# Differential attention pipeline: a third exp buffer, weight mixing and later stages one trip later on the PE, scalar and vector engines

A Trainium2 kernel in raw Bass, reviewed for correctness before it was run.

## The reference

~~~python
import math
import jax, jax.numpy as jnp
from jax import lax
import numpy as np
D_MODEL = 1024
BATCH = 1
SEQ = 256
DEPTH = 1
DEC_BATCH = 1
DEC_SEQ = 512
PAST_LEN = 128
GLA_HEADS = 4
GLA_DK = 64
GLA_DV = 128
GLA_GATE_RANK = 16
GLA_TAU = 16.0
GLA_CHUNK = 64
DIFF_HEADS = 4
DIFF_DH = 64
DIFF_DV = 2 * DIFF_DH
Q_BLOCK = 128
ROPE_THETA = 10000.0
N_EXPERTS = 16
EC_FACTOR = 2
D_EXPERT = 2 * D_MODEL
RMS_EPS = 1e-6
GLA_QK = GLA_HEADS * GLA_DK
GLA_V = GLA_HEADS * GLA_DV
DIFF_QK = DIFF_HEADS * 2 * DIFF_DH
DIFF_V = DIFF_HEADS * DIFF_DV
MIX_WIDTH = GLA_V + DIFF_V
IN_SIZES = (GLA_QK, GLA_QK, GLA_V, GLA_V, GLA_GATE_RANK, GLA_GATE_RANK, DIFF_QK, DIFF_QK, DIFF_V)
IN_WIDTH = sum(IN_SIZES)
kernel_name = "hymba_gla_diffattn_ec_moe_encoder"
def rms_norm(x, gain):
    xf = x.astype(jnp.float32)
    y = xf * lax.rsqrt(jnp.mean(xf * xf, axis=-1, keepdims=True) + RMS_EPS)
    return y * gain.astype(jnp.float32)
def lambda_init(layer):
    return 0.8 - 0.6 * math.exp(-0.3 * layer)
def apply_rope(x):
    T, dh = x.shape[1], x.shape[-1]
    inv_freq = jnp.power(ROPE_THETA, -jnp.arange(0, dh, 2, dtype=jnp.float32) / dh)
    ang = jnp.arange(T, dtype=jnp.float32)[:, None] * inv_freq[None, :]
    cos = jnp.cos(ang)[None, :, None, None, :]
    sin = jnp.sin(ang)[None, :, None, None, :]
    x1, x2 = x[..., : dh // 2], x[..., dh // 2:]
    return jnp.concatenate([x1 * cos - x2 * sin, x2 * cos + x1 * sin], axis=-1)
def gla_chunked(q, k, v, log_a, strict):
    B, T, H, DK = q.shape
    DV = v.shape[-1]
    C = GLA_CHUNK
    N = T // C
    def blk(t):
        return t.reshape(B, N, C, H, t.shape[-1]).transpose(0, 3, 1, 2, 4).astype(jnp.float32)
    q, k, v, log_a = blk(q), blk(k), blk(v), blk(log_a)
    b = jnp.cumsum(log_a, axis=3)
    b_mid = b[:, :, :, C // 2 - 1: C // 2, :]
    b_last = b[:, :, :, C - 1: C, :]
    scores = jnp.einsum('bhncd,bhnsd->bhncs', q * jnp.exp(b - b_mid), k * jnp.exp(b_mid - b))
    idx = jnp.arange(C)
    mask = (idx[:, None] > idx[None, :]) if strict else (idx[:, None] >= idx[None, :])
    scores = jnp.where(mask, scores, 0.0)
    o_intra = jnp.einsum('bhncs,bhnse->bhnce', scores, v)
    u = jnp.einsum('bhncd,bhnce->nbhde', k * jnp.exp(b_last - b), v)
    decay = jnp.exp(b_last[:, :, :, 0, :]).transpose(2, 0, 1, 3)
    def step(s, inp):
        d, du = inp
        return d[..., None] * s + du, s
    s0 = jnp.zeros((B, H, DK, DV), jnp.float32)
    _, s_prev = lax.scan(step, s0, (decay, u))
    o_inter = jnp.einsum('bhncd,nbhde->bhnce', q * jnp.exp(b), s_prev)
    o = o_intra + o_inter
    return o.transpose(0, 2, 3, 1, 4).reshape(B, T, H, DV)
def gla_mixer(q, k, v, og, lr_f, lr_b, wg_f, bg_f, wg_b, bg_b, norm_g):
    B, T, _ = q.shape
    q = q.reshape(B, T, GLA_HEADS, GLA_DK).astype(jnp.float32) * (GLA_DK ** -0.5)
    k = k.reshape(B, T, GLA_HEADS, GLA_DK)
    v = v.reshape(B, T, GLA_HEADS, GLA_DV)
    z_f = (lr_f @ wg_f).astype(jnp.float32) + bg_f.astype(jnp.float32)
    z_b = (lr_b @ wg_b).astype(jnp.float32) + bg_b.astype(jnp.float32)
    la_f = (jax.nn.log_sigmoid(z_f) / GLA_TAU).reshape(B, T, GLA_HEADS, GLA_DK)
    la_b = (jax.nn.log_sigmoid(z_b) / GLA_TAU).reshape(B, T, GLA_HEADS, GLA_DK)
    o_f = gla_chunked(q, k, v, la_f, False)
    fl = lambda t: jnp.flip(t, axis=1)
    o_b = fl(gla_chunked(fl(q), fl(k), fl(v), fl(la_b), True))
    o = rms_norm(o_f + o_b, norm_g).reshape(B, T, GLA_V)
    return o * jax.nn.silu(og.astype(jnp.float32))
def diff_attention(q, k, v, qn_g, kn_g, lq1, lk1, lq2, lk2, norm_g, lam_init):
    B, T, _ = q.shape
    q = q.reshape(B, T, DIFF_HEADS, 2, DIFF_DH)
    k = k.reshape(B, T, DIFF_HEADS, 2, DIFF_DH)
    v = v.reshape(B, T, DIFF_HEADS, DIFF_DV).astype(jnp.float32)
    q = apply_rope(rms_norm(q, qn_g)) * (DIFF_DH ** -0.5)
    k = apply_rope(rms_norm(k, kn_g))
    f32 = jnp.float32
    lam = (jnp.exp(jnp.sum(lq1.astype(f32) * lk1.astype(f32)))
           - jnp.exp(jnp.sum(lq2.astype(f32) * lk2.astype(f32))) + lam_init)
    nb = T // Q_BLOCK
    qb = q.reshape(B, nb, Q_BLOCK, DIFF_HEADS, 2, DIFF_DH).transpose(1, 0, 2, 3, 4, 5)
    def block(qblk):
        s = jnp.einsum('bqhmd,bkhmd->bhmqk', qblk, k)
        p = jax.nn.softmax(s, axis=-1)
        w = p[:, :, 0] - lam * p[:, :, 1]
        return jnp.einsum('bhqk,bkhe->bqhe', w, v)
    o = lax.map(block, qb)
    o = o.transpose(1, 0, 2, 3, 4).reshape(B, T, DIFF_HEADS, DIFF_DV)
    o = rms_norm(o, norm_g) * (1.0 - lam_init)
    return o.reshape(B, T, DIFF_V)
def expert_choice_ffn(h, w_router, w_gate, w_up, w_down):
    B, T, D = h.shape
    n = B * T
    cap = max(1, EC_FACTOR * n // N_EXPERTS)
    xt = h.reshape(n, D)
    aff = jax.nn.softmax((xt @ w_router).astype(jnp.float32), axis=-1)
    gates, idx = lax.top_k(aff.T, cap)
    xe = xt[idx]
    a = jnp.einsum('ecd,edf->ecf', xe, w_gate)
    u = jnp.einsum('ecd,edf->ecf', xe, w_up)
    ye = jnp.einsum('ecf,efd->ecd', jax.nn.silu(a) * u, w_down).astype(jnp.float32)
    ye = ye * gates[..., None]
    out = jnp.zeros((n, D), jnp.float32).at[idx.reshape(-1)].add(ye.reshape(-1, D))
    return out.reshape(B, T, D)
def encoder_layer(x, layer, norm1_g, w_in, gla_wg_f, gla_bg_f, gla_wg_b, gla_bg_b, gla_norm_g,
                  qk_norm_q, qk_norm_k, lambda_q1, lambda_k1, lambda_q2, lambda_k2, diff_norm_g,
                  w_out, norm2_g, w_router, w_gate, w_up, w_down):
    dt = x.dtype
    h = rms_norm(x, norm1_g).astype(dt)
    proj = h @ w_in
    offs = [int(o) for o in np.cumsum(IN_SIZES)[:-1]]
    gq, gk, gv, gog, glr_f, glr_b, dq, dk, dv = jnp.split(proj, offs, axis=-1)
    a = gla_mixer(gq, gk, gv, gog, glr_f, glr_b, gla_wg_f, gla_bg_f, gla_wg_b, gla_bg_b, gla_norm_g)
    d = diff_attention(dq, dk, dv, qk_norm_q, qk_norm_k, lambda_q1, lambda_k1, lambda_q2,
                       lambda_k2, diff_norm_g, lambda_init(layer))
    mix = jnp.concatenate([a, d], axis=-1).astype(dt)
    x = x + (mix @ w_out).astype(dt)
    h2 = rms_norm(x, norm2_g).astype(dt)
    x = x + expert_choice_ffn(h2, w_router, w_gate, w_up, w_down).astype(dt)
    return x
def setup_inputs(seed: int = 0) -> dict:
    key = jax.random.key(seed)
    ks = jax.random.split(key, 24)
    f32 = jnp.float32
    nrm = lambda k, shape, scale: jax.random.normal(k, shape, f32) * scale
    gain = lambda k, n: 1.0 + 0.01 * jax.random.normal(k, (DEPTH, n), f32)
    return {
        "x_prompt": jax.random.normal(ks[0], (BATCH, SEQ, D_MODEL), f32),
        "x_sample": jax.random.normal(ks[1], (DEC_BATCH, DEC_SEQ, D_MODEL), f32),
        "norm1_g": gain(ks[2], D_MODEL),
        "w_in": nrm(ks[3], (DEPTH, D_MODEL, IN_WIDTH), D_MODEL ** -0.5),
        "gla_wg_f": nrm(ks[4], (DEPTH, GLA_GATE_RANK, GLA_QK), GLA_GATE_RANK ** -0.5),
        "gla_bg_f": nrm(ks[5], (DEPTH, GLA_QK), 0.1),
        "gla_wg_b": nrm(ks[6], (DEPTH, GLA_GATE_RANK, GLA_QK), GLA_GATE_RANK ** -0.5),
        "gla_bg_b": nrm(ks[7], (DEPTH, GLA_QK), 0.1),
        "gla_norm_g": gain(ks[8], GLA_DV),
        "qk_norm_q": gain(ks[9], DIFF_DH),
        "qk_norm_k": gain(ks[10], DIFF_DH),
        "lambda_q1": nrm(ks[11], (DEPTH, DIFF_DH), 0.1),
        "lambda_k1": nrm(ks[12], (DEPTH, DIFF_DH), 0.1),
        "lambda_q2": nrm(ks[13], (DEPTH, DIFF_DH), 0.1),
        "lambda_k2": nrm(ks[14], (DEPTH, DIFF_DH), 0.1),
        "diff_norm_g": gain(ks[15], DIFF_DV),
        "w_out": nrm(ks[16], (DEPTH, MIX_WIDTH, D_MODEL), MIX_WIDTH ** -0.5),
        "norm2_g": gain(ks[17], D_MODEL),
        "w_router": nrm(ks[18], (DEPTH, D_MODEL, N_EXPERTS), D_MODEL ** -0.5),
        "w_gate": nrm(ks[19], (DEPTH, N_EXPERTS, D_MODEL, D_EXPERT), D_MODEL ** -0.5),
        "w_up": nrm(ks[20], (DEPTH, N_EXPERTS, D_MODEL, D_EXPERT), D_MODEL ** -0.5),
        "w_down": nrm(ks[21], (DEPTH, N_EXPERTS, D_EXPERT, D_MODEL), D_EXPERT ** -0.5),
    }
def reference(x_prompt, x_sample, norm1_g, w_in, gla_wg_f, gla_bg_f, gla_wg_b, gla_bg_b,
              gla_norm_g, qk_norm_q, qk_norm_k, lambda_q1, lambda_k1, lambda_q2, lambda_k2,
              diff_norm_g, w_out, norm2_g, w_router, w_gate, w_up, w_down):
    y_prompt = x_prompt
    y_sample = x_sample
    for l in range(DEPTH):
        lw = (norm1_g[l], w_in[l], gla_wg_f[l], gla_bg_f[l], gla_wg_b[l], gla_bg_b[l],
              gla_norm_g[l], qk_norm_q[l], qk_norm_k[l], lambda_q1[l], lambda_k1[l],
              lambda_q2[l], lambda_k2[l], diff_norm_g[l], w_out[l], norm2_g[l],
              w_router[l], w_gate[l], w_up[l], w_down[l])
        y_prompt = encoder_layer(y_prompt, l, *lw)
        y_sample = encoder_layer(y_sample, l, *lw)
    return (y_prompt, y_sample)
_drawn_inputs = setup_inputs
def setup_inputs(seed=0):
    import zlib
    import numpy as np
    out = dict(_drawn_inputs(seed))
    spreads = {}
    factors = {'norm1_g': 3.751,
     'gla_bg_f': 3.957,
     'gla_bg_b': 3.818,
     'gla_norm_g': 28.106,
     'qk_norm_q': 5.307,
     'qk_norm_k': 6.133,
     'lambda_k2': 2.758,
     'diff_norm_g': 97.638,
     'norm2_g': 17.052}
    for name, (base, spread) in spreads.items():
        noise = np.random.default_rng([zlib.crc32(name.encode()), seed]).standard_normal(out[name].shape)
        drawn = base * np.exp(spread * noise) if base else spread * noise
        out[name] = __import__('jax').numpy.asarray(drawn.astype(out[name].dtype))
    for name, factor in factors.items():
        out[name] = (out[name] * factor).astype(out[name].dtype)
    return out
~~~

## The kernel before

This version passed the check below.

Parts that the change does not touch are left out, as marked.

~~~python
from contextlib import ExitStack
import numpy as np
import concourse.bass as bass
from concourse import mybir
from concourse.alu_op_type import AluOpType as ALU
ACT = mybir.ActivationFunctionType
F32 = mybir.dt.float32
F32R = mybir.dt.float32r
U32 = mybir.dt.uint32
AX_X = mybir.AxisListType.X
P = 128
D = 1024
KD = D // P
T_PROMPT, T_SAMPLE = 256, 512
TOK = T_PROMPT + T_SAMPLE
NT = TOK // P
GROUPS = ((0, 2), (2, 4))
HEADS = 4
DK, DV = 64, 128
RANK = 16
CHUNK = 64
NCH = TOK // CHUNK
SL = 512
C_QK, C_V, C_OG, C_LR = 0, 512, 1024, 1536
C_DQ, C_DK, C_DV = 1568, 2080, 2592
SLICES = (C_QK, C_DQ, C_DK, C_V, C_DV, C_OG)
EPS = 1e-6
TAU = 16.0
LAM_INIT = 0.2
NE = 16
FE = 2 * D
CAP_P, CAP_S = 2 * T_PROMPT // NE, 2 * T_SAMPLE // NE
CAP = CAP_P + CAP_S
NPAIR = NE // 2
FS = 512
NS = FE // FS
FC = FS // P
RAW = 8
CONV = 4
AHEAD = 3
TW = 2048
def tile_plan():
# ... lines 43 to 49 left out
    for n, u in enumerate(body):
        plan.append(u)
        if u == ("tok", 4, NT - 1):
            plan += [("gate", 0, 0), ("gate", 0, 1)]
        if n >= lag and n - lag < 2 * NT:
            v = n - lag
            plan.append(("rope", v // NT, v % NT))
# ... lines 57 to 66 left out
class Chain:
    def __init__(self, eng, sem):
        self.eng, self.sem, self.n, self.base = eng, sem, 0, 0
    def mark(self, ins):
        self.n += 1
        return ins.then_inc(self.sem, 1)
    def own(self):
        self.eng.wait_ge(self.sem, self.base + self.n)
    def link(self, ins):
        self.mark(ins)
        self.own()
def build(nc, a, y_prompt, y_sample, h2_dram):
    ctx = ExitStack()
    with ctx:
        def sb(name, shape, dt=F32):
            return ctx.enter_context(nc.sbuf_tensor(name, shape, dt))
        def sem(name):
            return ctx.enter_context(nc.semaphore(name))
        ps = ctx.enter_context(nc.psum_tensor("ps", [P, 8, 512], F32))
# ... lines 86 to 94 left out
        X = at("X", 131072, [P, NT, D])
        HT = at("HT", 155648, [P, KD, TOK])
# ... lines 97 to 116 left out
        XE = at("XE", 180224, [P, D])
# ... lines 118 to 137 left out
        W = [ring[:, s, :].rearrange("p (k n) -> p k n", k=KD) for s in range(2)]
        o = 2 * 4096
        Q = part(o, 3072).rearrange("p (h t) -> p h t", h=HEADS); o += 3072
        K = part(o, 3072).rearrange("p (h t) -> p h t", h=HEADS); o += 3072
        V = part(o, 3072).rearrange("p (t n) -> p t n", t=NT); o += 3072
        VD = part(o, 3072).rearrange("p (t n) -> p t n", t=NT); o += 3072
        OG = part(o, 3072).rearrange("p (t n) -> p t n", t=NT); o += 3072
        QT = part(o, 3072).rearrange("p (h t) -> p h t", h=HEADS); o += 3072
        KT = part(o, 3072).rearrange("p (h t) -> p h t", h=HEADS); o += 3072
        OA = part(o, 3072).rearrange("p (t n) -> p t n", t=NT); o += 3072
        assert o == 8 * 4096
        OD = K.rearrange("p h t -> p (h t)").rearrange("p (t n) -> p t n", t=NT)
# ... lines 150 to 154 left out
        t2 = [part(0, SL, hnf), part(SL, SL, hnf)]
        gains = OG[:, 0, 0:256].rearrange("p (m d) -> p m d", m=4)
        lamv = OG[:, 0, 256:512].rearrange("p (m d) -> p m d", m=4)
        tabf = tabs[:].rearrange("p a b c -> p (a b c)")
        htf = HT[:].rearrange("p k t -> p (k t)")
        zT1, zT2, cum = (part(4096 + n * TOK, TOK) for n in range(3))
        qtil = [part(4096 + 3 * TOK, TOK), part(0, TOK, htf)]
        ktil = [part(4096 + 4 * TOK, TOK), part(TOK, TOK, htf)]
        qhat = [part(0, TOK, tabf), part(2 * TOK, TOK, htf)]
        khat = [part(2 * D - TOK, TOK, hnf), part(3 * TOK, TOK, htf)]
        khT = [part(0, TOK).rearrange("p (t c) -> p t c", t=NT),
               part(4 * TOK, TOK, htf).rearrange("p (t c) -> p t c", t=NT)]
        states = [part(TOK, NCH * DV).rearrange("p (n e) -> p n e", n=NCH),
                  part(5 * TOK, NCH * DV, htf).rearrange("p (n e) -> p n e", n=NCH)]
        Ssb = [part(0, TOK, hnf).rearrange("p (t c) -> p t c", t=NT),
               part(7 * TOK, TOK, htf).rearrange("p (t c) -> p t c", t=NT)]
        bmid = part(TOK, NCH, hnf)
        blast = part(TOK + NCH, NCH, hnf)
        decay = [part(TOK + (2 + n) * NCH, NCH, hnf) for n in range(2)]
        qf = Q.rearrange("p h t -> p (h t)")
        prob = [part(0, 1024, qf).rearrange("p (m n) -> p m n", m=2),
                part(1024, 1024, qf).rearrange("p (m n) -> p m n", m=2)]
        wmix = [part(2048, 512, qf), part(2560, 512, qf)]
        wT = [part(1024, 512, hnf).rearrange("p (t c) -> p t c", t=4),
              part(1536, 512, hnf).rearrange("p (t c) -> p t c", t=4)]
        square = [part(0, SL, hnf), part(SL, SL, hnf)]
        h2T = [part(n * D, D, qf).rearrange("p (k c) -> p k c", k=KD) for n in range(2)]
        junk = part(2 * D, D, qf)
        junk1 = ring[:, 6, 0:1024]
        iota = scanm[:]
        aff = lrT[0:NE, :]
        topv = part(0, CAP, tabf)[0:NE]
        topf = part(CAP, CAP, tabf)[0:NE]
        topi = part(2 * CAP, CAP, tabf)[0:NE].bitcast(U32)
        gidx = part(3 * CAP, NE + 1, tabf).bitcast(U32)
        grow = part(3 * CAP + 24, NE, tabf)
        gate = part(3 * CAP + 48, NE, tabf)
        def slice_raw(n, k):
            if n % 2 == 0:
                return W[1][:, k, :]
            if k < 6:
                return (OA if n == len(SLICES) - 1 else OG)[:, k, :]
            return gnorm[:, (k - 6) * SL:(k - 5) * SL]
        def slice_low(n, k):
            if n % 2 == 0:
                return wil[:, k, :]
            if k < 6:
                return (wil_oa if n == len(SLICES) - 1 else wil_og)[:, k, :]
            return wil_gn[:, k - 6, :]
        def wout_high(f, k):
# ... lines 205 to 228 left out
        s_kt, s_ktc, s_sc, s_pred, s_u, s_st, s_o, s_oc = (sem(n) for n in
            ("keys_turned", "keys_copied", "gla_scores", "gla_masked", "state_updates", "states_done",
             "gla_out", "gla_out_copied"))
        s_s, s_mx, s_p, s_w, s_wt, s_wtc, s_pv, s_pvc = (sem(n) for n in
            ("scores", "row_max", "exps", "weights_mixed", "weights_turned", "weights_copied", "attn_out",
             "attn_out_copied"))
        s_c, s_cm = sem("mix_factor"), sem("second_map_scaled")
        s_ego, s_vare, s_rte, s_mix = sem("exp_gate"), sem("variance_heads"), sem("root_heads"), sem("mixed")
        s_mt, s_mta, s_mtd, s_op, s_x1 = (sem(n) for n in
# ... lines 238 to 255 left out
        UNITS = tile_plan()
        NCONST = 20
# ... lines 258 to 267 left out
        LR_COPIED = sum(evacuated_by(k[0]) == "act" for k in UNITS[:UNITS.index(("lr", 0, 1)) + 1])
        NEXT_SLICE = {slice_end(n - 1): n for n in range(1, len(SLICES))}
        n_free_a = sum(evacuated_by(k[0]) == "act" for k in UNITS)
        n_free_d = sum(evacuated_by(k[0]) == "dve" for k in UNITS)
        TILES = weight_plan()
        NTI = len(TILES)
        assert NTI % RAW == 0 and NTI % CONV == 0
        place = {t: n for n, t in enumerate(TILES)}
        def tile_used(i, kind, q):
            return s_used, NTI * i + (place[kind, q, 1] + 1)
        ATT = [(g, h, t) for g in range(2) for t in range(GROUPS[g][1]) for h in range(HEADS)]
        block = ctx.enter_context(nc.Block())
        @block.sync
        def _(sp):
# ... lines 282 to 285 left out
            def load_slice(n):
# ... lines 287 to 291 left out
                else:
                    sp.dma_start((OA if n == len(SLICES) - 1 else OG), src[:, 0:6, :]).then_inc(s_win[1], 16)
                    sp.dma_start(gnorm[:].rearrange("p (k n) -> p k n", k=2), src[:, 6:8, :])\
                        .then_inc(s_win[1], 16)
# ... lines 296 to 300 left out
            sp.wait_ge(s_lamd, 1)
            for n in range(1, len(SLICES)):
                load_slice(n)
            sp.wait_ge(s_unit, len(UNITS))
            for t in range(NT):
                src = a["x_prompt"][0] if t < 2 else a["x_sample"][0]
# ... lines 307 to 348 left out
        def _(pool):
# ... lines 350 to 356 left out
            for v in range(2 * NT):
# ... lines 358 to 361 left out
                B = tabs[:, 2 * s + 1, pos, :]
# ... lines 363 to 394 left out
        def _(pe):
# ... lines 396 to 415 left out
            for u, (kind, s, t) in enumerate(UNITS):
# ... lines 417 to 419 left out
                if kind == "qk":
                    t0, n = GROUPS[t]
                    for k in range(KD):
                        if s == 0 and t == 0:
                            slice_ready(0, k)
                        mm = three(ps[:, b, 0:n * P].rearrange("p (t c) -> p t c", t=n),
# ... lines 426 to 429 left out
                elif kind == "lr":
                    if t == 0:
                        pe.wait_ge(s_lrh, 1)
                        pe.wait_ge(s_lrl, 1)
                    t0, n = GROUPS[t]
                    for k in range(KD):
                        mm = three(ps[0:2 * RANK, b, 0:n * P].rearrange("p (t c) -> p t c", t=n),
# ... lines 437 to 440 left out
                elif kind == "gate":
                    t0, n = GROUPS[t]
                    if t == 0:
                        pe.wait_ge(s_wg, 32)
# ... lines 445 to 463 left out
            def gate_logits(h):
                pe.wait_ge(s_zb, 2 * h)
                for g, (t0, n) in enumerate(GROUPS):
                    pe.matmul(ps[:, g, 0:n * P], wg[:, h, :], lrT[:, t0 * P:(t0 + n) * P],
                              start=True, stop=True).then_inc(s_z, 1)
            for h in range(HEADS):
# ... lines 470 to 472 left out
                def scores(g):
                    t0, n = GROUPS[g]
                    if 2 * h + g >= 1:
                        pe.wait_ge(s_pred, 2 * h + g)
# ... lines 477 to 482 left out
                def updates(g):
                    t0, n = GROUPS[g]
                    pe.wait_ge(s_ktc, 2 * h + g + 1)
                    if 2 * h + g >= 1:
# ... lines 487 to 493 left out
                def outputs(g):
                    t0, n = GROUPS[g]
                    pe.wait_ge(s_pred, 2 * h + g + 1)
                    pe.wait_ge(s_st, 2 * h + g + 1)
# ... lines 498 to 503 left out
                            c = 2 * (t0 + t) + odd
                            mm = pe.matmul(ps[odd * CHUNK:(odd + 1) * CHUNK, 4 + g, t * P:(t + 1) * P],
                                           qhat[b][:, c * CHUNK:(c + 1) * CHUNK], states[b][:, c, :],
                                           start=False, stop=True, skip_group_check=True)
                    mm.then_inc(s_o, 1)
                pe.wait_ge(s_qt, 2 * (h + 1))
                scores(0)
                pe.wait_ge(s_kh, h + 1)
                for g, (t0, n) in enumerate(GROUPS):
                    if h >= 1:
                        pe.wait_ge(s_oc, 2 * (h - 1) + g + 1)
                    for t in range(n):
                        mm = pe.transpose(ps[:, 4 + g, t * P:(t + 1) * P],
                                          khat[b][:, (t0 + t) * P:(t0 + t + 1) * P], ident[:])
                    mm.then_inc(s_kt, 1)
                updates(0)
                scores(1)
                updates(1)
                outputs(0)
                outputs(1)
            pe.wait_ge(s_oc, 2 * HEADS)
            for i in range(len(ATT) + 3):
                if i < len(ATT):
                    g, h, t = ATT[i]
                    t0, n = GROUPS[g]
                    if i >= 3:
                        pe.wait_ge(s_p, 2 * (i - 2))
                    for m in range(2):
                        r = slice(m * DK, (m + 1) * DK)
                        mm = pe.matmul(ps[:, 2 * (i % 3) + m, 0:n * P],
                                       QT[r, h, (t0 + t) * P:(t0 + t + 1) * P],
                                       KT[r, h, t0 * P:(t0 + n) * P], start=True, stop=True)
                    mm.then_inc(s_s, 1)
                if 2 <= i < len(ATT) + 2:
                    v = i - 2
                    n = GROUPS[ATT[v][0]][1]
                    pe.wait_ge(s_w, v + 1)
                    if v >= 1:
                        pe.wait_ge(s_wtc, v)
                    for k in range(n):
                        mm = pe.transpose(ps[:, 6, k * P:(k + 1) * P],
                                          wmix[v % 2][:, k * P:(k + 1) * P], ident[:])
                    mm.then_inc(s_wt, 1)
                if i >= 3:
                    v = i - 3
                    g, h, t = ATT[v]
                    t0, n = GROUPS[g]
                    pe.wait_ge(s_wtc, v + 1)
                    if v >= 1:
                        pe.wait_ge(s_pvc, v)
                    for k in range(n):
                        mm = pe.matmul(ps[:, 7, 0:DV], wT[v % 2][:, k, :],
                                       VD[:, t0 + k, h * DV:(h + 1) * DV], start=(k == 0), stop=(k == n - 1))
                    mm.then_inc(s_pv, 1)
            def turn(src, b0, done):
                for k in range(KD):
                    mm = pe.transpose(ps[:, b0 + k // 4, (k % 4) * P:(k % 4 + 1) * P], src(k), ident[:])
                    if k % 4 == 3:
                        mm.then_inc(done, 1)
            for t in range(NT + 3):
                if t < NT:
                    pe.wait_ge(s_mix, 2 * t + 2)
                    if t >= 1:
                        pe.wait_ge(s_mtd, 2 * t)
                    turn(lambda k: (OA if k < 4 else OD)[:, t, (k % 4) * P:(k % 4 + 1) * P], 0, s_mt)
                if 1 <= t <= NT:
                    v = t - 1
                    if v == 0:
                        pe.wait_ge(s_pvc, len(ATT))
                        pe.wait_ge(s_wtc, len(ATT))
                    pe.wait_ge(s_mtd, 2 * (v + 1))
                    for f in range(2):
# ... lines 576 to 623 left out
            def use_tile(i, n):
# ... lines 625 to 635 left out
                else:
                    h_, l_ = (w[:, c, :].rearrange("p (f d) -> p f d", f=2) for w in (wh, wl))
                    s = q % NS
                    for f in range(2):
                        ff = 2 * part_ + f
                        for half in range(2):
                            d = slice(half * 512, (half + 1) * 512)
                            mm = products(ps[0:CAP, 4 + half, :], (gTh[:, ff, :], gTl[:, ff, :]),
                                          h_[:, f, d], l_[:, f, d], s == 0 and ff == 0,
                                          s == NS - 1 and ff == FC - 1)
                mm.then_inc(s_used, 1)
            def turn_hidden(i, q):
# ... lines 648 to 654 left out
            def pair(i, last):
                for q in range(2 * NS):
# ... lines 657 to 662 left out
                    if q >= 1:
                        turn_hidden(i, q - 1)
                    turns = q % NS == 1 and not (last and q > NS)
                    if turns:
                        turn_rows(2 * i + (q // NS + 1), 0, None)
# ... lines 668 to 684 left out
                for u in range(2 * NT):
                    t, half = u // 2, u % 2
                    if u >= len(banks):
                        pe.wait_ge(s_acc, 2 * NT * i + (u - len(banks) + 1))
                    for j in range(2):
                        for part_ in (Yh, Yl):
                            mm = pe.matmul(ps[:, banks[u % len(banks)], :], sel[j][0:CAP, t * P:(t + 1) * P],
                                           part_[j][0:CAP, half * 512:(half + 1) * 512],
                                           start=(j == 0 and part_ is Yh), stop=(j == 1 and part_ is Yl))
                    mm.then_inc(s_scat, 1)
                pe.wait_ge(s_acc, 2 * NT * i + 2 * NT)
# ... lines 696 to 701 left out
        def _(act):
# ... lines 703 to 715 left out
            ):
                with nc.allow_non_contiguous_dma(reason="256 gate biases, one a partition and head"):
                    act.dma_start(dst, src).then_inc(s_const, 16)
                n += 1
# ... lines 720 to 738 left out
            act.wait_ge(s_lamd, 1)
            act.activation(nlam[:, 2:4], nlam[:, 0:2], ACT.Exp).then_inc(s_lame, 1)
            for t in range(NT + 1):
                if t < NT:
# ... lines 743 to 752 left out
            def softplus(h):
                act.wait_ge(s_absz, h + 1)
                ch.link(act.activation(zT2, zT2, ACT.Exp, scale=-1.0))
                act.activation(zT2, zT2, ACT.Ln, bias=1.0).then_inc(s_sp, 1)
            def factors(h):
                b = h % 2
                act.wait_ge(s_dmid, h + 1)
                if h >= 2:
                    act.wait_ge(s_sc, 2 * (h - 1))
                act.activation(qtil[b], zT1, ACT.Exp, scale=1.0 / TAU)
                act.activation(ktil[b], zT1, ACT.Exp, scale=-1.0 / TAU).then_inc(s_e1, 1)
                if h >= 2:
                    act.wait_ge(s_o, 2 * (h - 1))
                act.activation(qhat[b], cum, ACT.Exp, scale=1.0 / TAU).then_inc(s_e3, 1)
                act.wait_ge(s_dlast, h + 1)
                if h >= 2:
                    act.wait_ge(s_kt, 2 * (h - 1))
                    act.wait_ge(s_st, 2 * (h - 1))
                act.activation(khat[b], zT2, ACT.Exp, scale=1.0 / TAU).then_inc(s_e4, 1)
                act.activation(decay[b], blast, ACT.Exp, scale=1.0 / TAU).then_inc(s_dec, 1)
            for u, (kind, s, t) in enumerate(UNITS):
                b = u % 8
# ... lines 775 to 777 left out
                if kind == "qk":
                    t0, n = (0, T_PROMPT) if t == 0 else (T_PROMPT, T_SAMPLE)
                    dst, sc = (Q, DK ** -0.5) if s < 2 else (K, 1.0)
                    for half in range(2):
                        h = 2 * (s % 2) + half
                        src = ps[half * DK:(half + 1) * DK, b, 0:n]
                        act.mul(dst[0:DK, h, t0:t0 + n], src, sc)
                        last = act.mul(dst[DK:P, h, t0:t0 + n], src, sc)
                    last.then_inc(s_free_a, 1)
                elif kind == "lr":
# ... lines 788 to 807 left out
                    act.copy(dst[:, t, :], ps[:, b, :]).then_inc(s_free_a, 1)
            for h in range(HEADS):
                for g, (t0, n) in enumerate(GROUPS):
                    act.wait_ge(s_kt, 2 * h + g + 1)
                    if h >= 2:
                        act.wait_ge(s_u, 2 * (h - 2) + g + 1)
                    act.copy(khT[h % 2][:, t0:t0 + n, :], ps[:, 4 + g, 0:n * P]
                             .rearrange("p (t c) -> p t c", t=n)).then_inc(s_ktc, 1)
                if h + 1 < HEADS:
                    softplus(h + 1)
                    factors(h + 1)
                else:
                    act.wait_ge(s_free_a, n_free_a)
                    act.activation(OG, OG, ACT.Silu).then_inc(s_ego, 1)
                for g, (t0, n) in enumerate(GROUPS):
                    act.wait_ge(s_o, 2 * h + g + 1)
                    act.copy(OA[:, t0:t0 + n, h * DV:(h + 1) * DV], ps[:, 4 + g, 0:n * P]
                             .rearrange("p (t c) -> p t c", t=n)).then_inc(s_oc, 1)
            def wout_high_part(f, k):
                act.wait_ge(s_wout, 32)
                act.copy(wout_high(f, k), W[f][:, k, :]).then_inc(s_woh, 1)
            for i in range(len(ATT) + 3):
                if i < len(ATT):
                    g, h, t = ATT[i]
                    n = GROUPS[g][1] * P
                    act.wait_ge(s_mx, i + 1)
                    if i >= 2:
                        act.wait_ge(s_w, i - 1)
                    for m in range(2):
                        act.activation(prob[i % 2][:, m, 0:n], ps[:, 2 * (i % 3) + m, 0:n], ACT.Exp,
                                       bias=st[:, 56 + 2 * (i % 2) + m:57 + 2 * (i % 2) + m],
                                       accum_out=st[:, 60 + 2 * (i % 2) + m:61 + 2 * (i % 2) + m]).then_inc(s_p, 1)
                if 1 <= i <= len(ATT):
                    v = i - 1
                    n = GROUPS[ATT[v][0]][1] * P
                    b = 2 * (v % 2)
                    act.wait_ge(s_c, v + 1)
                    if v >= 2:
                        act.wait_ge(s_wt, v - 1)
                    act.mul(wmix[v % 2][:, 0:n], prob[v % 2][:, 1, 0:n], st[:, 164 + b:165 + b]).then_inc(s_cm, 1)
                if 2 <= i < len(ATT) + 2:
                    v = i - 2
                    n = GROUPS[ATT[v][0]][1]
                    act.wait_ge(s_wt, v + 1)
                    if v >= 2:
                        act.wait_ge(s_pv, v - 1)
                    act.copy(wT[v % 2][:, 0:n, :], ps[:, 6, 0:n * P]
                             .rearrange("p (t c) -> p t c", t=n)).then_inc(s_wtc, 1)
                if i >= 3:
                    v = i - 3
                    g, h, t = ATT[v]
                    act.wait_ge(s_pv, v + 1)
                    act.copy(OD[:, GROUPS[g][0] + t, h * DV:(h + 1) * DV], ps[:, 7, 0:DV]).then_inc(s_pvc, 1)
                if 6 <= i < 6 + 2 * KD and i % 2 == 0:
                    wout_high_part(0, (i - 6) // 2)
            act.wait_ge(s_vare, 1)
            act.activation(st[:, 112:160], st[:, 64:112], ACT.Sqrt).then_inc(s_rte, 1)
            act.wait_ge(s_s, len(ATT))
            for k in range(KD):
                wout_high_part(1, k)
            for t in range(NT + 2):
                if t < NT:
                    for f in range(2):
                        act.wait_ge(s_mt, 2 * t + f + 1)
                        act.copy(HTh[:, 4 * f:4 * f + 4, t * P:(t + 1) * P],
                                 ps[:, f, :].rearrange("p (k c) -> p k c", k=4)).then_inc(s_mta, 1)
                if 1 <= t <= NT:
                    v = t - 1
                    act.wait_ge(s_x1, 2 * (v + 1))
                    act.activation(junk, X[:, v, :], ACT.Square, accum_out=st[:, v:v + 1]).then_inc(s_ss2, 1)
                    act.wait_ge(s_var2, v + 1)
# ... lines 879 to 886 left out
            act.wait_ge(s_lmx, 1)
            act.activation(st[:, 64:160], st[:, 64:160], ACT.Exp).then_inc(s_lex, 1)
            def split(i, n):
                act.wait_ge(s_land[n % RAW], i * (16 * NTI // RAW) + 16 * (n // RAW + 1))
                if not (isinstance(i, int) and i == 0 and n < CONV):
                    act.wait_ge(s_used, i * NTI + (n - CONV + 1))
                act.copy(wh[:, n % CONV, :], raw[:, n % RAW, :]).then_inc(s_wh, 1)
# ... lines 894 to 897 left out
            def y_copy(i, j):
                act.wait_ge(s_sel, 2 * i + (j + 1))
                act.wait_ge(*tile_used(i, "d", NS * (j + 1) - 1))
                for half in range(2):
                    act.mul(Yh[j][0:CAP, half * 512:(half + 1) * 512], ps[0:CAP, 4 + half, :],
                            cur[0:CAP, 1:2]).then_inc(s_yh, 1)
            def pair(i, last):
                for n in range(NTI):
                    kind, q, part_ = TILES[n]
                    if part_ == 0 and kind == "u" and q >= 1:
                        act.wait_ge(s_hT, 8 * i + q)
                        act.copy(gTh[:], ps[:, 6, 0:FC * CAP].rearrange("p (f c) -> p f c", f=FC))\
                            .then_inc(s_gth, 1)
                    turns = kind in "ud" and q % NS == (1 if kind == "u" else 0) and part_ == 0 \
                        and (kind == "u" or q % NS == 0) and not (last and q >= NS)
                    if turns:
                        e = 2 * i + (q // NS + 1)
                        xt_copy(e, 0 if kind == "u" else 1, (q // NS + 1) % 2)
                    if n >= 1 and TILES[n - 1][0] == "u" and TILES[n - 1][2] == 1:
                        qq = TILES[n - 1][1]
                        act.wait_ge(*tile_used(i, "u", qq))
                        act.activation(hid[0:CAP], ps[0:CAP, qq % 2, :], ACT.Silu).then_inc(s_silu, 1)
                    if n >= 1 and TILES[n - 1] == ("d", NS - 1, 1):
                        y_copy(i, 0)
                    if n == place["d", 2 * NS - 1, 0]:
                        act.wait_ge(s_hT, 8 * i + 2 * NS)
                        act.copy(gTh[:], ps[:, 6, 0:FC * CAP].rearrange("p (f c) -> p f c", f=FC))\
                            .then_inc(s_gth, 1)
                    if not (last and n + AHEAD >= NTI):
                        split(i, n + AHEAD) if n + AHEAD < NTI else split(i + 1, n + AHEAD - NTI)
                y_copy(i, 1)
# ... lines 929 to 936 left out
        def _(dve):
# ... lines 938 to 981 left out
            def logits(h):
                if h >= 1:
                    dve.wait_ge(s_e1, h)
                for g, (t0, n) in enumerate(GROUPS):
                    if h >= 1:
                        dve.wait_ge(s_z, 2 * (h - 1) + g + 1)
# ... lines 988 to 1025 left out
            for u, (kind, s, t) in enumerate(UNITS):
                if u + 1 in NEXT_SLICE:
                    if NEXT_SLICE[u + 1] == 4:
                        rope_add(2 * NT - 1)
                    low_parts(NEXT_SLICE[u + 1])
                if kind == "gate" and t == 1:
                    logits(0)
                    sums(0)
# ... lines 1034 to 1058 left out
                ch.link(dve.tensor_tensor(t1[v % 2].rearrange("p (m c) -> p m c", m=8),
                                          yr[v % 2].rearrange("p (m c) -> p m c", m=8),
                                          tabs[:, 2 * s, pos, :].unsqueeze(1).broadcast_to([P, 8, DK]),
                                          ALU.mult))
            dve.wait_ge(s_unit, len(UNITS))
            for b in range(2):
                ch.mark(dve.memset(Ssb[b], 0.0))
                ch.link(dve.memset(states[b], 0.0))
            def mask(h, g):
                t0, n = GROUPS[g]
                dve.wait_ge(s_sc, 2 * h + g + 1)
                if h >= 2:
# ... lines 1071 to 1078 left out
            def carry(h, g):
                t0, n = GROUPS[g]
                b = h % 2
                dve.wait_ge(s_u, 2 * h + g + 1)
# ... lines 1083 to 1108 left out
            hsums = st[:, 64:112].rearrange("p (t m) -> p t m", t=NT)
            roots = st[:, 112:160].rearrange("p (t m) -> p t m", t=NT)
            heads = lambda x: x.rearrange("p (h c) -> p h c", h=HEADS)
            def head_squares(o_, m, t):
                ch.link(dve.tensor_tensor(square[m], o_[:, t, :], o_[:, t, :], ALU.mult))
            def head_sums(o_, m, t):
                ch.mark(dve.tensor_reduce(hsums[:, t, 4 * m:4 * m + 4], heads(square[m]), AX_X, ALU.add))
            def head_gain(o_, m, t):
                ch.mark(dve.tensor_tensor(heads(o_[:, t, :]), heads(o_[:, t, :]),
                                          og_gain[:, m, :].unsqueeze(1).broadcast_to([P, HEADS, DV]), ALU.mult))
            def head_gate(t):
                ch.own()
                ch.mark(dve.tensor_tensor(OA[:, t, :], OA[:, t, :], OG[:, t, :], ALU.mult))
            def beside(i):
                if i == 0:
                    dve.wait_ge(s_oc, 2 * HEADS)
                    dve.wait_ge(s_ego, 1)
                if i < 4 * NT:
                    t = i // 4
                    ch.own()
                    (head_squares, head_sums, head_gain, lambda o_, m, t: head_gate(t))[i % 4](OA, 0, t)
                if i >= 7 and (i - 7) % 4 == 0 and (i - 7) // 4 < NT:
                    t = (i - 7) // 4
                    dve.wait_ge(s_pvc, 4 * (t + 1))
                    head_squares(OD, 1, t)
                    head_sums(OD, 1, t)
                    head_gain(OD, 1, t)
            def wout_low_part(f, k):
                dve.wait_ge(s_woh, KD * f + k + 1)
                dve.tensor_tensor(wout_low[f][:, k, :], W[f][:, k, :], wout_high(f, k).bitcast(F32),
                                  ALU.subtract).then_inc(s_wol, 1)
            for i in range(len(ATT) + 1):
                if i < len(ATT):
                    n = GROUPS[ATT[i][0]][1] * P
                    b, b3 = 2 * (i % 2), 2 * (i % 3)
                    dve.wait_ge(s_s, i + 1)
                    if i >= 2:
                        dve.wait_ge(s_p, 2 * (i - 1))
                    dve.tensor_reduce(st[:, 56 + b:58 + b], ps[:, b3:b3 + 2, 0:n], AX_X, ALU.max, negate=True)\
                        .then_inc(s_mx, 1)
                if i >= 1:
                    v = i - 1
                    n = GROUPS[ATT[v][0]][1] * P
                    b = 2 * (v % 2)
                    dve.wait_ge(s_p, 2 * v + 2)
                    ch.link(dve.reciprocal(st[:, 160 + b:162 + b], st[:, 60 + b:62 + b]))
                    dve.tensor_tensor(st[:, 164 + b:165 + b], st[:, 161 + b:162 + b], nlam[:, 0:1],
                                      ALU.mult).then_inc(s_c, 1)
                    beside(v)
                    dve.wait_ge(s_cm, v + 1)
                    dve.scalar_tensor_tensor(wmix[v % 2][:, 0:n], prob[v % 2][:, 0, 0:n],
                                             st[:, 160 + b:161 + b], wmix[v % 2][:, 0:n],
                                             ALU.mult, ALU.add).then_inc(s_w, 1)
                if 8 <= i < 8 + 2 * KD and i % 2 == 0:
                    wout_low_part(0, (i - 8) // 2)
            beside(4 * NT + 3)
            ch.own()
            dve.tensor_scalar(st[:, 64:112], st[:, 64:112], 1.0 / DV, EPS, ALU.mult, ALU.add).then_inc(s_vare, 1)
            dve.wait_ge(s_rte, 1)
            ch.link(dve.reciprocal(st[:, 112:160], st[:, 112:160]))
            def scale_heads(t):
                for m, o_ in enumerate((OA, OD)):
                    dve.tensor_tensor(heads(o_[:, t, :]), heads(o_[:, t, :]),
                                      roots[:, t, 4 * m:4 * m + 4].unsqueeze(2).broadcast_to([P, HEADS, DV]),
                                      ALU.mult).then_inc(s_mix, 1)
            scale_heads(0)
            for t in range(NT + 2):
                if t + 1 < NT:
                    scale_heads(t + 1)
                if t < NT:
                    for f in range(2):
                        dve.wait_ge(s_mta, 2 * t + f + 1)
                        dve.tensor_tensor(MTl[:, t, 4 * f:4 * f + 4, :],
                                          ps[:, f, :].rearrange("p (k c) -> p k c", k=4),
                                          HTh[:, 4 * f:4 * f + 4, t * P:(t + 1) * P].bitcast(F32),
                                          ALU.subtract).then_inc(s_mtd, 1)
                if t == 0:
# ... lines 1186 to 1270 left out
            def pair(i, last):
                for n in range(NTI):
                    kind, q, part_ = TILES[n]
                    if n == 0:
                        next_rows(i, 0)
                        selection(i, 0)
                    if part_ == 0 and kind == "u" and q >= 1:
                        dve.wait_ge(s_gth, 8 * i + q)
                        dve.tensor_tensor(gTl[:], ps[:, 6, 0:FC * CAP].rearrange("p (f c) -> p f c", f=FC),
                                          gTh[:].bitcast(F32), ALU.subtract).then_inc(s_gtl, 1)
                    turns = kind in "ud" and q % NS == (1 if kind == "u" else 0) and part_ == 0 \
                        and (kind == "u" or q % NS == 0) and not (last and q >= NS)
                    if turns:
                        e = 2 * i + (q // NS + 1)
                        xt_copy(e, 0 if kind == "u" else 1, (q // NS + 1) % 2)
                        if kind == "d" and q == 0 and not last:
                            next_rows(i, 1)
                    if n >= 1 and TILES[n - 1][0] == "u" and TILES[n - 1][2] == 1:
                        qq = TILES[n - 1][1]
                        dve.wait_ge(s_silu, 8 * i + (qq + 1))
                        dve.tensor_tensor(hid[0:CAP], hid[0:CAP], ps[0:CAP, 2 + qq % 2, :], ALU.mult)\
                            .then_inc(s_hid, 1)
                    if n >= 1 and TILES[n - 1] == ("d", NS - 1, 1):
                        y_copy(i, 0)
                        dve.wait_ge(s_yl, 4 * i + 2)
# ... lines 1296 to 1304 left out
                for u in range(2 * NT):
                    dve.wait_ge(s_scat, 2 * NT * i + (u + 1))
                    x = X[:, u // 2, (u % 2) * 512:(u % 2 + 1) * 512]
                    dve.tensor_tensor(x, x, ps[:, banks[u % len(banks)], :], ALU.add).then_inc(s_acc, 1)
            xt_copy(0, 0, 0)
            xt_copy(0, 1, 0)
# ... lines 1311 to 1320 left out
_INPUTS = ("x_prompt", "x_sample", "norm1_g", "w_in", "gla_wg_f", "gla_bg_f", "gla_wg_b", "gla_bg_b",
           "gla_norm_g", "qk_norm_q", "qk_norm_k", "lambda_q1", "lambda_k1", "lambda_q2", "lambda_k2",
           "diff_norm_g", "w_out", "norm2_g", "w_router", "w_gate", "w_up", "w_down")
def shape_constants():
# ... lines 1325 to 1328 left out
    A = np.concatenate([cos, cos], 1).reshape(4, P, DK).transpose(1, 0, 2)
    B = np.concatenate([-sin, sin], 1).reshape(4, P, DK).transpose(1, 0, 2)
# ... lines 1331 to 1340 left out
def kernel(**inputs):
# ... lines 1342 to 1347 left out
    for name, x in data.items():
        arrays[f"in_{name}"] = x
        aps[name] = nc.dram_tensor(f"in_{name}", x.shape, mybir.dt.from_np(x.dtype), kind="ExternalInput").ap()
    y_prompt = nc.dram_tensor("y_prompt", (1, T_PROMPT, D), F32, kind="ExternalOutput").ap()
    y_sample = nc.dram_tensor("y_sample", (1, T_SAMPLE, D), F32, kind="ExternalOutput").ap()
    h2 = nc.dram_tensor("h2_rows", (TOK, D), F32, kind="Internal").ap()
# ... lines 1354 to 1357 left out
~~~

## The change

The attention loop is given more slack between the exponentials and the mixing of the two softmax maps. A third `prob` buffer in the idle front of `HT` lets exps run further ahead. The vector engine first prepares the mix factors of one block, then finishes the block before it. The transposes, weight copies, value products and output copies each move one trip later to match, and the head statistics of the attention output move with them.

~~~diff
--- before.py
+++ after.py
@@ -172,9 +172,10 @@
         blast = part(TOK + NCH, NCH, hnf)
         decay = [part(TOK + (2 + n) * NCH, NCH, hnf) for n in range(2)]
         qf = Q.rearrange("p h t -> p (h t)")
         prob = [part(0, 1024, qf).rearrange("p (m n) -> p m n", m=2),
-                part(1024, 1024, qf).rearrange("p (m n) -> p m n", m=2)]
+                part(1024, 1024, qf).rearrange("p (m n) -> p m n", m=2),
+                part(0, 1024, htf).rearrange("p (m n) -> p m n", m=2)]
         wmix = [part(2048, 512, qf), part(2560, 512, qf)]
         wT = [part(1024, 512, hnf).rearrange("p (t c) -> p t c", t=4),
               part(1536, 512, hnf).rearrange("p (t c) -> p t c", t=4)]
         square = [part(0, SL, hnf), part(SL, SL, hnf)]
@@ -521,9 +522,9 @@
                 updates(1)
                 outputs(0)
                 outputs(1)
             pe.wait_ge(s_oc, 2 * HEADS)
-            for i in range(len(ATT) + 3):
+            for i in range(len(ATT) + 4):
                 if i < len(ATT):
                     g, h, t = ATT[i]
                     t0, n = GROUPS[g]
                     if i >= 3:
@@ -533,20 +534,20 @@
                         mm = pe.matmul(ps[:, 2 * (i % 3) + m, 0:n * P],
                                        QT[r, h, (t0 + t) * P:(t0 + t + 1) * P],
                                        KT[r, h, t0 * P:(t0 + n) * P], start=True, stop=True)
                     mm.then_inc(s_s, 1)
-                if 2 <= i < len(ATT) + 2:
-                    v = i - 2
+                if 3 <= i < len(ATT) + 3:
+                    v = i - 3
                     n = GROUPS[ATT[v][0]][1]
                     pe.wait_ge(s_w, v + 1)
                     if v >= 1:
                         pe.wait_ge(s_wtc, v)
                     for k in range(n):
                         mm = pe.transpose(ps[:, 6, k * P:(k + 1) * P],
                                           wmix[v % 2][:, k * P:(k + 1) * P], ident[:])
                     mm.then_inc(s_wt, 1)
-                if i >= 3:
-                    v = i - 3
+                if i >= 4:
+                    v = i - 4
                     g, h, t = ATT[v]
                     t0, n = GROUPS[g]
                     pe.wait_ge(s_wtc, v + 1)
                     if v >= 1:
@@ -825,17 +826,17 @@
                              .rearrange("p (t c) -> p t c", t=n)).then_inc(s_oc, 1)
             def wout_high_part(f, k):
                 act.wait_ge(s_wout, 32)
                 act.copy(wout_high(f, k), W[f][:, k, :]).then_inc(s_woh, 1)
-            for i in range(len(ATT) + 3):
+            for i in range(len(ATT) + 4):
                 if i < len(ATT):
                     g, h, t = ATT[i]
                     n = GROUPS[g][1] * P
                     act.wait_ge(s_mx, i + 1)
-                    if i >= 2:
-                        act.wait_ge(s_w, i - 1)
+                    if i >= 3:
+                        act.wait_ge(s_w, i - 2)
                     for m in range(2):
-                        act.activation(prob[i % 2][:, m, 0:n], ps[:, 2 * (i % 3) + m, 0:n], ACT.Exp,
+                        act.activation(prob[i % 3][:, m, 0:n], ps[:, 2 * (i % 3) + m, 0:n], ACT.Exp,
                                        bias=st[:, 56 + 2 * (i % 2) + m:57 + 2 * (i % 2) + m],
                                        accum_out=st[:, 60 + 2 * (i % 2) + m:61 + 2 * (i % 2) + m]).then_inc(s_p, 1)
                 if 1 <= i <= len(ATT):
                     v = i - 1
@@ -843,19 +844,19 @@
                     b = 2 * (v % 2)
                     act.wait_ge(s_c, v + 1)
                     if v >= 2:
                         act.wait_ge(s_wt, v - 1)
-                    act.mul(wmix[v % 2][:, 0:n], prob[v % 2][:, 1, 0:n], st[:, 164 + b:165 + b]).then_inc(s_cm, 1)
-                if 2 <= i < len(ATT) + 2:
-                    v = i - 2
+                    act.mul(wmix[v % 2][:, 0:n], prob[v % 3][:, 1, 0:n], st[:, 164 + b:165 + b]).then_inc(s_cm, 1)
+                if 3 <= i < len(ATT) + 3:
+                    v = i - 3
                     n = GROUPS[ATT[v][0]][1]
                     act.wait_ge(s_wt, v + 1)
                     if v >= 2:
                         act.wait_ge(s_pv, v - 1)
                     act.copy(wT[v % 2][:, 0:n, :], ps[:, 6, 0:n * P]
                              .rearrange("p (t c) -> p t c", t=n)).then_inc(s_wtc, 1)
-                if i >= 3:
-                    v = i - 3
+                if i >= 4:
+                    v = i - 4
                     g, h, t = ATT[v]
                     act.wait_ge(s_pv, v + 1)
                     act.copy(OD[:, GROUPS[g][0] + t, h * DV:(h + 1) * DV], ps[:, 7, 0:DV]).then_inc(s_pvc, 1)
                 if 6 <= i < 6 + 2 * KD and i % 2 == 0:
@@ -1126,43 +1127,51 @@
                 if i < 4 * NT:
                     t = i // 4
                     ch.own()
                     (head_squares, head_sums, head_gain, lambda o_, m, t: head_gate(t))[i % 4](OA, 0, t)
-                if i >= 7 and (i - 7) % 4 == 0 and (i - 7) // 4 < NT:
-                    t = (i - 7) // 4
+                if i >= 8 and (i - 8) % 4 == 0:
+                    t = (i - 8) // 4
                     dve.wait_ge(s_pvc, 4 * (t + 1))
                     head_squares(OD, 1, t)
                     head_sums(OD, 1, t)
                     head_gain(OD, 1, t)
             def wout_low_part(f, k):
                 dve.wait_ge(s_woh, KD * f + k + 1)
                 dve.tensor_tensor(wout_low[f][:, k, :], W[f][:, k, :], wout_high(f, k).bitcast(F32),
                                   ALU.subtract).then_inc(s_wol, 1)
-            for i in range(len(ATT) + 1):
+            for i in range(len(ATT) + 2):
                 if i < len(ATT):
                     n = GROUPS[ATT[i][0]][1] * P
                     b, b3 = 2 * (i % 2), 2 * (i % 3)
                     dve.wait_ge(s_s, i + 1)
                     if i >= 2:
                         dve.wait_ge(s_p, 2 * (i - 1))
                     dve.tensor_reduce(st[:, 56 + b:58 + b], ps[:, b3:b3 + 2, 0:n], AX_X, ALU.max, negate=True)\
                         .then_inc(s_mx, 1)
-                if i >= 1:
+                if 1 <= i <= len(ATT):
                     v = i - 1
-                    n = GROUPS[ATT[v][0]][1] * P
                     b = 2 * (v % 2)
                     dve.wait_ge(s_p, 2 * v + 2)
+                    if v >= 2:
+                        dve.wait_ge(s_w, v - 1)
                     ch.link(dve.reciprocal(st[:, 160 + b:162 + b], st[:, 60 + b:62 + b]))
                     dve.tensor_tensor(st[:, 164 + b:165 + b], st[:, 161 + b:162 + b], nlam[:, 0:1],
                                       ALU.mult).then_inc(s_c, 1)
-                    beside(v)
+                if i >= 2:
+                    v = i - 2
+                    n = GROUPS[ATT[v][0]][1] * P
+                    b = 2 * (v % 2)
                     dve.wait_ge(s_cm, v + 1)
-                    dve.scalar_tensor_tensor(wmix[v % 2][:, 0:n], prob[v % 2][:, 0, 0:n],
+                    dve.scalar_tensor_tensor(wmix[v % 2][:, 0:n], prob[v % 3][:, 0, 0:n],
                                              st[:, 160 + b:161 + b], wmix[v % 2][:, 0:n],
                                              ALU.mult, ALU.add).then_inc(s_w, 1)
+                if 1 <= i <= len(ATT):
+                    beside(i - 1)
                 if 8 <= i < 8 + 2 * KD and i % 2 == 0:
                     wout_low_part(0, (i - 8) // 2)
-            beside(4 * NT + 3)
+            for t in (NT - 2, NT - 1):
+                ch.own()
+                beside(4 * t + 8)
             ch.own()
             dve.tensor_scalar(st[:, 64:112], st[:, 64:112], 1.0 / DV, EPS, ALU.mult, ALU.add).then_inc(s_vare, 1)
             dve.wait_ge(s_rte, 1)
             ch.link(dve.reciprocal(st[:, 112:160], st[:, 112:160]))
~~~

## The check

The check is the build for the chip, then a run in the instruction-level simulator with its race detector on. The run must end, and the outputs must be finite and agree with the reference within bounds. The ways it can end:

A. it passes
B. a data race: two accesses to the same memory (SBUF, PSUM or DRAM) that nothing orders, a PSUM bank conflict among them
C. a semaphore race: a wait that different increments can meet, or an increment or clear that is not ordered with a wait and can change what the wait sees
D. deadlock or hang: instructions wait on each other for ever, whether the build finds the cycle, the simulator stops, or the run times out
E. NaN or inf turns up in an output or on the way
F. wrong values: finite, but they differ from the reference by more than the check allows
G. a read of memory that was never written or still holds another tile's data, or an access out of bounds
H. the build refuses the kernel: no space, an operand or instruction that the hardware rules do not allow, or a check of the builder such as low-precision accumulation
I. the chip stops the program with an error

## The review, before the run

Sizes: `ATT` has 2·4 + 4·4 = 24 entries and NT is 6.

**`prob`, now three buffers.** Exp(i) on the scalar engine writes `prob[i % 3]`. `act.mul` reads map 1 and the vector engine's `scalar_tensor_tensor` reads map 0, both through `v % 3`. Reuse needs entry i−3 finished. `act.wait_ge(s_w, i - 2)` counts mixes 0..i−3, and each mix waited for `s_cm`, so the scale read is covered too. Columns 0:n are written before they are read, for n = 256 and 512.

**The new place, `part(0, 1024, htf)`.** It covers `qtil[1]` and part of `ktil[1]`, last read by PE scores for h = 3. Exp(2) follows `s_mx` 3, then `s_s` 3, then PE's `pe.wait_ge(s_oc, 2 * HEADS)`, so those reads are over. The next writer appears to be the `HTh` copy, which has the same shape as `HT`. It comes after mix 23, through `s_w`, the transpose, `s_wt` and the scalar engine's own wait. This is the place that deserves the least trust, because `wout_high` and the aliases are not shown. `wout_high(0, k)` is written during attention and needed through all of the output projection. It could not sit in `HT` if `HTh` does, since `HTh` is rewritten there for each token tile.

**Row sums, `st[60..63]`.** Exp(i) overwrites the sums of i−2, and the weaker `s_w` wait no longer covers their reader. `ch.link(dve.reciprocal(...))` for i−2 runs in vector trip i−1 and is waited for before max(i). Exp(i) waits for `s_mx` i+1, so the order holds.

**Reciprocals, `st[160 + b]`.** Mix(v) now runs after reciprocal(v+1), so two live at once in two slots. Reciprocal(v) must follow mix(v−2), and the added `dve.wait_ge(s_w, v - 1)` is exactly that. The Trainium skill's "VectorE: DVE Perf Modes" page says same-engine read-after-write needs a semaphore; the link supplies it here.

**Mix factor, `st[164 + b]`.** It is rewritten for v after vector trip v waited `s_cm` v−1, so mul(v−2) has read it.

**`wmix`, `wT`, banks 6 and 7.**
- mul(v) waits `s_wt` v−1, so transpose v−2 is done.
- copy(v) waits `s_pv` v−1.
- transpose(v) waits `s_wtc` v.
- product(v) waits `s_pvc` v.
- Score banks rotate by three behind `s_p` 2(i−2).

**Deadlock, by trip.**
- PE trip i needs exp(i−3), mix(i−3) from vector trip i−1, and copy(i−4) from scalar trip i−1.
- Scalar trip i needs max(i), factor(i−1), transpose(i−3) and product(i−4), all from trip i or earlier, with no cycle.
- Vector trip i needs exp(i−1) and mul(i−2), both from scalar trip i−1.
- `beside(i - 1)` waits at most `s_pvc` i−5, supplied by scalar trip i−2.
- `wout_low_part` still trails `wout_high_part` by two trips.

First trips: mix(0) comes in vector trip 2, transpose(0) in PE trip 3, product(0) in PE trip 4. They resolve without waiting on each other.

**Loop ends.** The vector loop has 26 trips, so factors cover v = 0..23 at i = 1..24 and mixes cover 0..23 at i = 2..25. PE and scalar have 28 trips, so v = i−3 and v = i−4 both reach 23. Each semaphore total is unchanged: `s_w`, `s_c`, `s_cm`, `s_wt`, `s_wtc`, `s_pv` and `s_pvc` reach 24, and `s_p` reaches 48.

**Head statistics.** In-loop `beside` indices 8, 12, 16 and 20 handle OD tiles 0..3. The tail calls `beside(24)` and `beside(28)` for tiles 4 and 5, waiting `s_pvc` 20 and 24. The `ch.own()` before each replaces the one that `beside` skips when i ≥ 24, protecting `square[1]`. OA still gets its 24 steps. OD squares share a trip with OA squares but use the other `square` half.

**Semaphores.** Each semaphore of this loop is raised by one engine in order. The vector engine's wait on its own `s_w` is for an instruction already issued.

**Numerics and operands.** The arithmetic and dtypes are unchanged, and all views that the change touches start at partition 0. In the mixing block, `n` is set again for `v = i - 2`.

Chances: A 90%, B 4%, C 1%, D 2%, E 0.5%, F 1.5%, G 0.5%, H 0.5%, I 0%.
Forecast: A

## The result

The version passed the check.

## An earlier try

An earlier version of this change failed with a data race:

~~~text
RaceCondition: Single-core race (core 0)
WRITE(st_93) without proper synchronization with prior op READ(st_93) which is DVE instruction #323, but this WRITE is only synchronized with DVE instructions through #321.
Prior Instruction I-6701 : DVE TensorScalarPtr wait:S[second_map_scaled]>=1 out=[dt.float32@ring_49_set+10240:[[32768, 128], [1, 256]]] in=[dt.float32@ring_49_set+8192:[[32768, 128], [1, 256]], dt.float32@st_93_set+160:[[192, 128], [1, 1]], dt.float32@ring_49_set+10240:[[32768, 128], [1, 256]]] op0=AluOpType.mult reverse0=False op1=AluOpType.add reverse1=False apply_transpose=False is_tensor_scalar_addr=False is_scalar_tensor_tensor=True is_tensor_tensor_scan=False negate_second_output=False  update:S[weights_mixed]++1
Current Instruction I-6708 : DVE Reciprocal wait:S[exps]>=6 out=[dt.float32@st_93_set+160:[[192, 128], [1, 2]]] in=[dt.float32@st_93_set+60:[[192, 128], [1, 2]]]  update:S[dve_step]++1
~~~

From that version to this one:

~~~diff
--- before.py
+++ after.py
@@ -1145,34 +1145,37 @@
                     dve.wait_ge(s_s, i + 1)
                     if i >= 2:
                         dve.wait_ge(s_p, 2 * (i - 1))
                     dve.tensor_reduce(st[:, 56 + b:58 + b], ps[:, b3:b3 + 2, 0:n], AX_X, ALU.max, negate=True)\
                         .then_inc(s_mx, 1)
                 if 1 <= i <= len(ATT):
                     v = i - 1
                     b = 2 * (v % 2)
                     dve.wait_ge(s_p, 2 * v + 2)
+                    if v >= 2:
+                        dve.wait_ge(s_w, v - 1)
                     ch.link(dve.reciprocal(st[:, 160 + b:162 + b], st[:, 60 + b:62 + b]))
                     dve.tensor_tensor(st[:, 164 + b:165 + b], st[:, 161 + b:162 + b], nlam[:, 0:1],
                                       ALU.mult).then_inc(s_c, 1)
                 if i >= 2:
                     v = i - 2
                     n = GROUPS[ATT[v][0]][1] * P
                     b = 2 * (v % 2)
                     dve.wait_ge(s_cm, v + 1)
                     dve.scalar_tensor_tensor(wmix[v % 2][:, 0:n], prob[v % 3][:, 0, 0:n],
                                              st[:, 160 + b:161 + b], wmix[v % 2][:, 0:n],
                                              ALU.mult, ALU.add).then_inc(s_w, 1)
                 if 1 <= i <= len(ATT):
                     beside(i - 1)
                 if 8 <= i < 8 + 2 * KD and i % 2 == 0:
                     wout_low_part(0, (i - 8) // 2)
             for t in (NT - 2, NT - 1):
+                ch.own()
                 beside(4 * t + 8)
             ch.own()
             dve.tensor_scalar(st[:, 64:112], st[:, 64:112], 1.0 / DV, EPS, ALU.mult, ALU.add).then_inc(s_vare, 1)
             dve.wait_ge(s_rte, 1)
             ch.link(dve.reciprocal(st[:, 112:160], st[:, 112:160]))
             def scale_heads(t):
                 for m, o_ in enumerate((OA, OD)):
                     dve.tensor_tensor(heads(o_[:, t, :]), heads(o_[:, t, :]),
                                       roots[:, t, 4 * m:4 * m + 4].unsqueeze(2).broadcast_to([P, HEADS, DV]),
~~~

## Which parts matter

Each of these was run through the same check:

- the change without its part at lines 829 to 837 (from `for i in range(len(ATT) + 3):`) of the kernel before: failed with a data race ("RaceCondition: Single-core race (core 0) / READ(ring_49) without proper synchronization with prior op WRITE(ring_49) which is Activation instruction #241, but this READ is only synchronized with Activation instructions through #239. / Prior Instruction I-5153 : ACT Activation out=[dt.float32@ring_49_set+8704:[[32768, 128], [1, 256]], dt.float32@st_93_set+61:[[192, 128], [1, 1]]] in=[dt.float32@ps_set+1536:[[4096, 128], [1, 256]], dt.float32@st_93_set+57:[[192, 128], [1, 1]], 1, 0] func=ActivationFunctionType.Exp  update:S[exps]++1")
- the change without its part at lines 847 to 857 (from `act.mul(wmix[v % 2][:, 0:n], prob[v % 2][:, 1, 0:n], st[:, 164 + b:165`) of the kernel before: was refused by the build ("IndexError: list index out of range /   line 1363, in kernel: build(nc, aps, y_prompt, y_sample, h2) /   line 702, in build: @block.scalar")
- the change without its part at lines 1149 to 1164 (from `if i >= 1:`) of the kernel before: was refused by the build ("IndexError: list index out of range /   line 1355, in kernel: build(nc, aps, y_prompt, y_sample, h2) /   line 937, in build: @block.vector")

## Why

The change passes because each buffer that now lives a trip longer is still ordered before its next writer, by an added or adjusted wait or by one that was already there. ATT has 2·4 + 4·4 = 24 entries.

**Reciprocal slots.** `st[160 + b]` has two slots, and `mix(v)` (the `scalar_tensor_tensor`) now runs after the reciprocal of v+1. The reciprocal of v must therefore follow `mix(v−2)`. The earlier try decides this. In its report the write waits `exps` ≥ 6, so 2v + 2 = 6 and v = 2. The read waits `second_map_scaled` ≥ 1, so it is mix 0. Both use offset 160.

No path ordered the two. Exp(2) has no `s_w` wait, since `if i >= 3` excludes it, and `beside(1)` marks its `head_sums` without waiting for it. Before the change, exp(i) waited `s_w` ≥ i−1, which covered mix(i−2). The looser wait dropped that cover. `dve.wait_ge(s_w, v - 1)` restores it: at v = 2 it waits for one mix, which is mix 0.

**`prob` indexing.** The writer and both readers must rotate alike. With the exp part left out, the exps kept `prob[i % 2]` while the scaling read `prob[v % 3]`. The reported write has 256 columns, so i < 8. It uses `st` 57 and 61, so i is even. It reads PSUM at 1536 = 3·512, so 2·(i % 3) + 1 = 3. Together these give i = 4, writing `prob[0]` map 1.

The reader is not printed. `mul(3)` in the same scalar trip fits: it reads `prob[0]` map 1, its `s_c` ≥ 4 leads back only to exp(3), and its `s_wt` ≥ 2 leads back, through transpose 1, to the weight copy of entry 0, the instruction just before exp(4). In the full change, reuse three entries later is covered by `act.wait_ge(s_w, i - 2)`.

**Row sums.** Exp(i) overwrites the sums of i−2. Their reader is the linked reciprocal in vector trip i−1, which finishes before max(i). `act.wait_ge(s_mx, i + 1)` then orders the exp. No run shown isolates this.

**Third buffer.** `part(0, 1024, htf)` covers `qtil[1]` and the front of `ktil[1]`. Exp(2) comes after `s_s` 3, which PE raises only after `pe.wait_ge(s_oc, 2 * HEADS)`, so the last gated-attention scores are done. The later `HTh` copies follow the last transposes, and so the last mix. How `HTh` and `wout_high` alias `HT` is not visible. The pass speaks for the placement; it does not show which wait carries it.

**Loop ends.** Two runs with parts left out failed on list indices. The old scalar stage `v = i - 3` in a loop of 28 reaches 24, and the old vector block `v = i - 1` in a loop of 26 does too. They show that bounds and offsets must move together, and nothing about ordering.

**Tail statistics.** `beside(24)` leaves `head_sums(OD, 1, 4)` reading `square[1]`, and `beside(28)` rewrites that buffer. Its `s_pvc` 24 leads back only to mix 23, which now precedes those sums in vector order. The `ch.own()` in front supplies the order. The one in front of `beside(24)` looks unneeded for `square[1]`, since `beside(21)` to `beside(23)` already waited. The earlier try stopped before this point, so the effect of either `ch.own()` alone is not run.

Whether the extra slack makes the kernel faster is not run.

## On a chip

The simulator pass says nothing of how long the loop takes on a chip; nothing shown measures it. The exps come from ScalarE tables that the Trainium skill's "ScalarE: Activation LUTs" page describes as measured off by up to 165 ULP on trn2 for inputs in [1,2), and computed off by up to 187 over [-10,10].

## The review in hindsight

The forecast was right. The deciding step was noticing that mixing one trip later keeps two reciprocals live at once: "Reciprocal(v) must follow mix(v−2), and the added `dve.wait_ge(s_w, v - 1)` is exactly that." The earlier try fails on exactly this pair without that line. The review also ordered the row sums through the link and `s_mx`, which holds. Its remark that the weaker `s_w` wait no longer covers their reader is right for exp(2), which has no such wait, but not for i ≥ 3: there the wait reaches mix(i−3), which vector trip i−1 issues after the linked reciprocal of i−2.

It closed `prob` by matching the rotation of writer and readers, and the loop ends by counting to 23. The runs with parts left out break at those places.

Another statement is too broad: "The `ch.own()` before each replaces the one that `beside` skips when i ≥ 24, protecting `square[1]`." Only the one before `beside(28)` has a pending reader of `square[1]`, the sums of tile 4. Before `beside(24)`, the own-waits of the three previous calls had already covered the sums of tile 3. The review also did not say why the old tail needed none: there `s_pvc` 24 led back to a mix issued after the sums of tile 4.

## What to carry to other kernels

When a wait is loosened to let one engine run ahead, list every buffer that wait covered, including small scalar columns and buffers on the other engine. Here exp's `s_w` wait had also been ordering the vector engine's own reciprocal against its own earlier mix. When a stage moves one trip later, recount the live copies of each rotating slot, make writer and readers use the same modulus, and recompute the last index at every loop end.
